# A change to a kernel

A Trainium2 kernel in Tile. Each change is traced through the code before it is run; then its result is given, and at the end why.

## The inputs

From the reference program:

~~~python
D_MODEL = 1024
BATCH = 1
SEQ = 512
DEPTH = 2
CTX_LEN = 256
GRID_W = 64
RMS_EPS = 1e-6
D_FF = 4 * D_MODEL
RW_HEADS = 8
RW_HEAD_DIM = 64
RW_WIDTH = RW_HEADS * RW_HEAD_DIM
RW_DECAY_RANK = 64
RW_ICLR_RANK = 64
RW_GATE_RANK = 128
RW_VRES_RANK = 32
RW_GN_EPS = 64e-5
RW_SPLIT = (RW_WIDTH, 2 * RW_WIDTH, 3 * RW_WIDTH,
            3 * RW_WIDTH + RW_DECAY_RANK,
            3 * RW_WIDTH + 2 * RW_DECAY_RANK,
            3 * RW_WIDTH + 2 * RW_DECAY_RANK + RW_ICLR_RANK,
            3 * RW_WIDTH + 2 * RW_DECAY_RANK + 2 * RW_ICLR_RANK)
RW_COLS = 3 * RW_WIDTH + 2 * RW_DECAY_RANK + 2 * RW_ICLR_RANK + RW_GATE_RANK
GLA_HEADS = 4
GLA_DK = 64
GLA_DV = 128
GLA_KW = GLA_HEADS * GLA_DK
GLA_VW = GLA_HEADS * GLA_DV
GLA_QKV_W = 2 * GLA_KW + GLA_VW
GLA_GATE_RANK = 16
GLA_TAU = 16.0
GLA_CHUNK = 64
GLA_SPLIT = (GLA_QKV_W, GLA_QKV_W + GLA_GATE_RANK, GLA_QKV_W + 2 * GLA_GATE_RANK)
GLA_COLS = GLA_QKV_W + 2 * GLA_GATE_RANK + GLA_VW
~~~

The reference program's inputs, by name, type and shape:

~~~text
x: float32 [1, 512, 1024]
c: float32 [1, 1024]
ctx: float32 [1, 256, 1024]
c_ctx: float32 [1024]
w_in: float32 [2, 1024, 5536]
rw_mu: float32 [2, 1920]
rw_w0: float32 [2, 2, 512]
rw_w_up: float32 [2, 2, 64, 512]
rw_a0: float32 [2, 2, 512]
rw_a_up: float32 [2, 2, 64, 512]
rw_g_up: float32 [2, 128, 512]
rw_k_k: float32 [2, 512]
rw_k_a: float32 [2, 512]
rw_r_k: float32 [2, 8, 64]
rw_gn_w: float32 [2, 512]
rw_gn_b: float32 [2, 512]
rw_vres_down: float32 [1, 512, 32]
rw_vres_up: float32 [1, 32, 512]
rw_vres_bias: float32 [1, 512]
rw_out: float32 [2, 512, 1024]
gla_conv: float32 [2, 3, 1024]
gla_alpha_up: float32 [2, 2, 16, 256]
gla_alpha_bias: float32 [2, 2, 256]
gla_norm_w: float32 [2, 128]
gla_out: float32 [2, 512, 1024]
merge_out: float32 [2, 1024, 1024]
mlp_w1: float32 [2, 1024, 4096]
mlp_w2: float32 [2, 4096, 1024]
ada_w: float32 [2, 1024, 6144]
ada_b: float32 [2, 6144]
norm_mix_pre: float32 [2, 1024]
norm_mix_post: float32 [2, 1024]
norm_ffn_pre: float32 [2, 1024]
norm_ffn_post: float32 [2, 1024]
~~~

## The kernel

This version passes the check below. Parts that the changes do not touch are left out, as marked.

~~~python
from collections import deque
from contextlib import ExitStack
import math
import numpy as np
import concourse.bass as bass
import concourse.tile as tile
from concourse import mybir
from concourse._compat import with_exitstack
F32 = mybir.dt.float32
F32R = mybir.dt.float32r
F16 = mybir.dt.float16
AF = mybir.ActivationFunctionType
ALU = mybir.AluOpType
PSUM = bass.MemoryType.PSUM
DRAM = bass.MemoryType.DRAM
P = 128
D = 1024
KT = 8
NCTX = 256
NLAT = 512
NT = NCTX + NLAT
NCH = NT // 64
L0 = NCTX
NL = 2
N_WIN = 44
NG = 3
# ... lines 27 to 32 left out
PAR_OFF = {}
_o = 0
for _n, _w in PAR_FIELDS:
    PAR_OFF[_n] = _o
    _o += _w
PAR_N = _o
# ... lines 39 to 45 left out
def constants():
# ... lines 47 to 53 left out
    same = (h[:, None] == h[None, :]).astype(np.float32)
# ... lines 55 to 64 left out
    for n in range(6):
        b = 1 << n
        same_b = i[:, None] // (2 * b) == j[None, :] // (2 * b)
        lo = same_b & ((i[:, None] // b) % 2 == 1) & ((j[None, :] // b) % 2 == 0)
# ... lines 69 to 77 left out
    for n, v in enumerate(VALS):
        c[:, C_VAL + n] = v
    return c, k
INPUTS = [
    ("xt", (P, KT, NT)), ("cc", (P, KT, 32)), ("const", (P, C_N)), ("masks", (P, M_N)), ("par", (P, NL, PAR_N)),
    ("ada", (NL, 3, KT, 4, P, 512)), ("win", (NL, N_WIN, P, D)), ("wout", (NL, 8, P, D)),
    ("wmrg", (NL, 8, P, D)), ("w1", (NL, 32, P, D)), ("w2", (NL, 4, 8, P, D)),
# ... lines 85 to 90 stand in the diff
    "nout": ((3, 2, 2), (2, 2, 1)),
    "cf": 0.5,
    "cg": 0.9,
    "la": 0.35,
    "ga": 0.5,
    "gb": 0.1,
    "dp": 0.65,
    "bf": 0.85,
    "f0": 0.1,
    "f1": 0.9,
# ... lines 101 to 108 stand in the diff
    "PE": (0.0, 190.0), "DVE": (0.0, 60.0), "ACT": (0.0, 60.0), "POOL": (0.0, 70.0), "SP": (0.0, 0.0),
}
WIN = 3413.0
WARM = 0.45
SLACK = 0.0
MODE = 2
AHEAD = 20.0
FORCE = None
GROUP = True
SPAN = 800e3
# ... lines 119 to 124 stand in the diff
        self.nodes = []
        self.clock = {e: 0.0 for e in ISSUE}
# ... lines 127 to 135 stand in the diff
        self.serial = {}
    def engine(self, key, eng):
        order = self
        class Engine:
            def __getattr__(self, op):
                fn = getattr(eng, op)
                def ask(*a, **k):
                    order.add(key, op, fn, a, k)
# ... lines 144 to 154 left out
        ps, pn = dims[0]
# ... lines 156 to 160 left out
        for _, m in ap.ap[1:]:
            n *= m
        return n
    def add(self, key, op, fn, a, k):
# ... lines 165 to 172 left out
        if key == "PE":
# ... lines 174 to 192 left out
            n["flow"] = min(n["flow"] * (n["cfg"][0] / 128.0) * (1.0 if n["cfg"][1] == 128 or lhs.dtype != F16 else 0.5), d)
            n["d"] = d
        elif key == "SP":
            n["d"] = 60.0
            b = 4.0
            for x in out.shape:
                b *= x
            n["bytes"] = b
        else:
# ... lines 202 to 208 stand in the diff
                    n["d"] = 90.0 + 0.85 * c
                elif op in ("tensor_copy", "tensor_scalar"):
                    n["d"] = 180.0 + 0.87 * c
                elif k.get("op") == ALU.pow:
# ... lines 213 to 216 left out
            else:
# ... lines 218 to 221 left out
                elif op == "tensor_copy" and onchip and all(x.tensor._space != PSUM for x in (out, *onchip)):
                    n["d"] = 150.0 + 0.53 * c
                else:
                    n["d"] = 150.0 + 1.05 * c
# ... lines 226 to 232 stand in the diff
                p["call"].append((fn, a, k))
                p["calls"] += 1
                p["d"] += n["d"]
                p["flow"] += n["flow"]
# ... lines 237 to 240 left out
    def depend(self):
        seen, banks = {}, {}
        for i, n in enumerate(self.nodes):
# ... lines 244 to 260 left out
            for r in n["w"]:
                ws, rs = seen.setdefault(r[0].name, ([], []))
# ... lines 263 to 265 left out
            for r in n["w"]:
                ws, rs = seen[r[0].name]
                inside = lambda q: r[1] <= q[1] and q[2] <= r[2] and r[3] <= q[3] and q[4] <= r[4]
                solid = n["eng"] != "PE"
                if solid:
                    ws[:] = [x for x in ws if not inside(x[1])]
                    rs[:] = [x for x in rs if not inside(x[1])]
                ws.append((i, r))
            for r in n["r"]:
                seen.setdefault(r[0].name, ([], []))[1].append((i, r))
            pre.discard(i)
            n["pre"] = pre
            n["post"] = []
        for i, n in enumerate(self.nodes):
# ... lines 280 to 288 stand in the diff
                t = r[0]
                if t._space != DRAM:
                    ts[t.name] = t
            n["tiles"] = ts
            for name, t in ts.items():
                left[name] = left.get(name, 0) + 1
                if name not in self.serial:
                    key = t.cap_key
                    kk = self.slots.setdefault(key, {"cap": t.bufs or t.tag_meta.bufs, "free": [], "used": 0, "next": {}, "n": {}, "t0": self.free0})
                    sub = "da" if name.startswith("da_") else ""
                    k = kk["n"].setdefault(sub, 0)
                    kk["next"].setdefault(sub, 0)
                    self.serial[name] = (key, k, sub)
                    kk["n"][sub] += 1
# ... lines 303 to 308 stand in the diff
        if FORCE is not None:
            self.force = FORCE.pop(0)
        for n in ns:
            want[n["i"]] = len(n["pre"])
            ready[n["i"]] = 0.0
            if not n["pre"]:
                cands[n["eng"]].append(n)
# ... lines 316 to 320 left out
        def slot_time(n):
            t, opens = 0.0, {}
            for name in n["tiles"]:
                if name not in self.alloc:
                    key, k, sub = self.serial[name]
# ... lines 326 to 338 left out
        def choose(e):
            c0 = self.clock[e]
            if FORCE is not None:
# ... lines 342 to 344 left out
                n = ns[q[0]]
                st = slot_time(n)
                if st is None:
                    return None
                s = max(c0, ready[n["i"]], st)
                if e == "PE" and n["cfg"] != self.cfg:
                    s = max(s, c0 + 93.0)
                if e == "ACT" and n["table"] is not None and n["table"] != self.table:
# ... lines 353 to 358 stand in the diff
                if st is None:
                    continue
                s = max(c0, r, st)
                if e == "PE":
                    if not n["dense"]:
                        s = max(c0, max(r + SLACK if r > 0 else 0.0, st))
                    if n["cfg"] != self.cfg:
                        s += 93.0
                if e == "ACT" and n["table"] is not None and n["table"] != self.table:
                    s += 1300.0
                best.append((s, n))
                if low is None or s < low:
                    low = s
            if low is None:
                return None
            tol = 100.0 if e == "PE" else AHEAD if e == "SP" else 20.0
            near = [x for x in best if x[0] <= low + tol]
# ... lines 376 to 381 stand in the diff
                m = ns[j]
                t = f + (ISSUE[n["eng"]][1] if m["eng"] != n["eng"] or n["eng"] == "SP" else 0.0)
                if t > ready[j]:
                    ready[j] = t
                    dirty.add(m["eng"])
        while done < len(ns):
# ... lines 388 to 390 left out
            es = [e for e in ISSUE if pick[e] is not None]
            if not es:
                raise RuntimeError("no node can be placed")
            e = min(es, key=lambda x: pick[x][0])
            s, n = pick[e]
            d = n["d"]
# ... lines 397 to 406 stand in the diff
                    self.alloc[name] = max(self.alloc[name], ends[vec["i"]] + 60.0)
                    fr = self.slots[self.serial[name][0]]["free"]
                    for q, y in enumerate(fr):
                        if y[1] == name:
                            fr[q] = (self.alloc[name], name)
                landed(vec, ends[vec["i"]])
                dirty |= set(ISSUE)
            if e == "DVE":
                vec = n
            self.clock[e] = f
            if e == "PE":
                self.cfg = n["cfg"]
# ... lines 419 to 426 stand in the diff
            if FORCE is not None:
                self.force[e].pop(0)
            out.append(n)
# ... lines 430 to 432 left out
            for name, t in n["tiles"].items():
                key, k, sub = self.serial[name]
                sl = self.slots[key]
                if name not in self.alloc:
                    self.alloc[name] = 0.0
                    sl["next"][sub] += 1
                    moved = True
                    if sl["used"] < sl["cap"]:
                        sl["used"] += 1
                    else:
# ... lines 443 to 449 stand in the diff
                dirty |= set(ISSUE)
            landed(n, f)
            for j in n["post"]:
                m = ns[j]
                want[j] -= 1
                if not want[j]:
                    cands[m["eng"]].append(m)
                    dirty.add(m["eng"])
# ... lines 458 to 475 left out
    def rank(self):
        ns = self.nodes
# ... lines 478 to 495 left out
        for _, n in sorted(enumerate(out), key=lambda x: (x[1]["s"], x[0])):
# ... lines 497 to 503 left out
def hybrid_kernel(ctx: ExitStack, tc: tile.TileContext, A: dict, out: bass.AP):
    nc = tc.nc
    od = Order(tc)
    pe, act, dve, pool, sp = (od.engine(k, e) for k, e in (
        ("PE", nc.tensor), ("ACT", nc.scalar), ("DVE", nc.vector), ("POOL", nc.gpsimd), ("SP", nc.sync)))
    cst = ctx.enter_context(tc.tile_pool(name="cst", bufs=1))
    prm = ctx.enter_context(tc.tile_pool(name="prm", bufs=1))
    smw = ctx.enter_context(tc.tile_pool(name="smw", bufs=1))
    wp = ctx.enter_context(tc.tile_pool(name="wp", bufs=3))
    hp = ctx.enter_context(tc.tile_pool(name="hp", bufs=8))
    sml = ctx.enter_context(tc.tile_pool(name="sml", bufs=2))
    dps = ctx.enter_context(tc.tile_pool(name="dps", bufs=1, space=PSUM))
    mps = ctx.enter_context(tc.tile_pool(name="mps", bufs=2, space=PSUM))
    ips = ctx.enter_context(tc.tile_pool(name="ips", bufs=2, space=PSUM))
    cps = ctx.enter_context(tc.tile_pool(name="cps", bufs=2, space=PSUM))
# ... lines 519 to 526 left out
    C = cst.tile([P, C_N], F32, name="C")
    sp.dma_start(out=C, in_=A["const"])
    PR = prm.tile([P, NL, PAR_N], F32, name="PR")
    sp.dma_start(out=PR, in_=A["par"])
# ... lines 531 to 533 left out
    SC = prm.tile([P, KT, 32], F32, name="SC")
    MT = [prm.tile([P, 6, KT, 2], F32, name=f"MT{i}") for i in range(NL)]
    AB = [prm.tile([P, 4, KT, 2], F32, name=f"AB{i}") for i in range(NL)]
    sp.dma_start(out=CC, in_=A["cc"])
# ... lines 538 to 541 left out
    ident = C[:, C_ID:C_ID + 128]
    ones = C[:, C_ONE:C_ONE + 1]
# ... lines 544 to 571 left out
    def mm(o, a, b, start=True, stop=True):
        pe.matmul(o, lhsT=a, rhs=b, start=start, stop=stop)
    STREAMS = (("l", L0, NLAT), ("c", 0, NCTX))
    class Ring:
        n = 0
        def tile(self, shape, dt, name, tag=None):
            pl, t = ((mps, "d"), (ips, "i"), (cps, "c"))[self.n % 3]
            self.n += 1
            return pl.tile(shape, dt, name=name, tag=t)
    ops = Ring()
    class One:
        def __init__(self, tag):
            self.tag = tag
# ... lines 585 to 590 stand in the diff
            i = q if c is None else c
            (hp_, ht, hb), (lp_, lt, lb) = slots[2 * q:2 * q + 2] if slots else ((wp, f"wh{i}", 2), (wp, f"wl{i}", 2))
            raw = wp.tile([P, 4, 128], F32, name="wr", tag=f"wr{i}", bufs=2)
            sp.dma_start(out=raw, in_=src.rearrange("p (k m) -> p k m", k=KT)[:, 4 * q:4 * q + 4])
            hi = hp_.tile([P, 4, 128], F32R, name="wh", tag=ht, bufs=hb)
            lo = lp_.tile([P, 4, 128], F32R, name="wl", tag=lt, bufs=lb)
            act.activation(out=hi, in_=raw, func=AF.Copy)
            lo_eng[q].tensor_tensor(out=lo, in0=raw, in1=hi.bitcast(F32), op=ALU.subtract)
            halves.append((hi, lo))
        return halves
    def dense_q(ps, w, acts, s, o, n):
        for q, (hi, lo) in enumerate(w):
            for k in range(4):
                ah, al = acts[k + 4 * q]
# ... lines 605 to 608 left out
    def dense(w, acts, streams, pl=ops, ps=None):
        if ps is None:
            ps = {}
            for s, o, n in streams:
                ps[s] = pl.tile([P, 512], F32, name="d")[:, 0:n]
        for q, (hi, lo) in enumerate(w):
            for s, o, n in streams:
                for k in range(4):
                    ah, al = acts[k + 4 * q]
                    for wi, (wt, at) in enumerate(((hi, ah), (hi, al), (lo, ah))):
                        mm(ps[s], wt[:, k, :], at[:, o:o + n], start=(q == 0 and k == 0 and wi == 0),
                           stop=(q == len(w) - 1 and k == 3 and wi == 2))
        return ps
    def dense_g(w, acts, streams, pl):
        ps = {}
        for s, o, n in streams:
            ps[s] = pl.tile([P, 512], F32, name="d")[:, 0:n]
        for q, (hi, lo) in enumerate(w):
            for s, o, n in streams:
                for k in range(4):
                    ah, al = acts[k + 4 * q]
# ... lines 630 to 639 left out
    def alloc_hl(tags, pl=hp):
        hi = pl.tile([P, NT], F32R, name="sh", tag=tags[0], bufs=8)
        lo = pl.tile([P, NT], F32R, name="sl", tag=tags[1], bufs=8)
        return hi, lo
    def split_into(hl, src, o, n, lo_eng):
        hi, lo = hl
        act.activation(out=hi[:, o:o + n], in_=src[:, o:o + n], func=AF.Copy)
        lo_eng.tensor_tensor(out=lo[:, o:o + n], in0=src[:, o:o + n], in1=hi.bitcast(F32)[:, o:o + n], op=ALU.subtract)
    def split(tags, src, o, n, pl=hp, lo_eng=pool):
# ... lines 649 to 651 left out
    def ada_steps(l, b0, pl, tag, bufs):
        acc = prm.tile([P, 512], F32, name="acc", tag="acc", bufs=1)
        for k in range(KT):
            for u in range(4):
                raw = pl.tile([P, 4, 128], F32, name="wa", tag=tag, bufs=bufs)
                sp.dma_start(out=raw, in_=A["ada"][l, b0 // 2, k, u].rearrange("p (g m) -> p g m", g=4))
                ps = ips.tile([P, 512], F32, name="da", tag="i")[:, 0:128]
                for g in range(4):
                    mm(ps[32 * g:32 * g + 32, :], SC[:, k, :], raw[:, g])
                au = acc[:, 128 * u:128 * u + 128]
                if k == 0:
                    act.activation(out=au, in_=ps, func=AF.Copy)
                else:
                    dve.tensor_tensor(out=au, in0=au, in1=ps, op=ALU.add)
                if k < KT - 1 or u < 3:
                    yield
        pt = ips.tile([P, 4, 4, 32], F32, name="da", tag="i")
        for s in range(4):
            mm(pt[:, s].rearrange("p g r -> p (g r)"), acc[:, 128 * s:128 * s + 128], ident)
        ob = PAR_OFF["adab"]
        for g in range(4):
            b, hf = divmod(g, 2)
            j0 = 4 * hf
            ab = PR[:, l, ob + 8 * (b0 + b) + j0:ob + 8 * (b0 + b) + j0 + 4]
            dve.tensor_tensor(
                out=MT[l][:, b0 + b, j0:j0 + 4, :], in0=pt[:, :, g, 0:2],
                in1=ab.unsqueeze(2).to_broadcast([P, 4, 2]), op=ALU.add)
        for w in {0: (0,), 2: (1,), 4: (2, 3)}[b0]:
            ada_mod(l, w)
        yield
# ... lines 682 to 689 left out
    SI = {"l": 0, "l2": 0, "c": 1}
    GROUPS = (("l", L0, 256), ("l2", L0 + 256, 256), ("c", 0, NCTX))
    def tok_tiles(streams):
        return [t for s, o, n in streams for t in range(o // 128, (o + n) // 128)]
    def rstd_a(S, streams, scale, eps, ps_pool, rb):
        nh = 2
        tt = tok_tiles(streams)
        pc = ps_pool.tile([P, 512], F32, name="d", tag="d")
# ... lines 698 to 705 left out
        act.activation(out=rb[:, 128 * lo_t:128 * hi_t].rearrange("p (n c) -> p n c", c=64),
                       in_=rnv.unsqueeze(2).to_broadcast([P, nh * (hi_t - lo_t), 64]), func=AF.Copy)
        return rb
    def rstd_b(rb, streams, ps_pool, use):
        for s, o, n in streams:
            b = ps_pool.tile([P, 512], F32, name="d", tag="d")
            for t in range(o // 128, (o + n) // 128):
                mm(b[:, 128 * t - o:128 * t - o + 128], rb[:, 128 * t:128 * t + 128], ident)
            use(s, o, n, b[:, 0:n])
# ... lines 715 to 738 stand in the diff
        yield
        b = psp.tile([P, 512], F32, name="d", tag="d")
        for t in range(nt):
            mm(b[:, 128 * t:128 * t + 128], rn[:, t:t + 1].to_broadcast([P, 128]), ident)
        return b[:, 0:n]
    CHAIN, PAIRS = CFG["ch"], CFG["pa"]
    def mod_out(t, j, l, which, grp, acts):
        s, o, n = grp
        hi, lo = acts[j]
        b = MT[l][:, 0 if which == 0 else 3, j, SI[s]:SI[s] + 1]
        act.activation(out=hi[:, o:o + n], in_=t, func=AF.Identity, bias=b)
        dve.scalar_tensor_tensor(out=lo[:, o:o + n], in0=t, scalar=b, in1=hi.bitcast(F32)[:, o:o + n],
                                 op0=ALU.add, op1=ALU.subtract)
# ... lines 752 to 758 stand in the diff
                                     in1=bc, op0=ALU.mult, op1=ALU.mult)
            (pool if j % 2 else dve).tensor_tensor(out=xs[j][:, o:o + n], in0=xs[j][:, o:o + n], in1=t, op=ALU.add)
            if store_x is not None:
                store_x(j, xs[j], o, n)
# ... lines 763 to 769 stand in the diff
            dve.scalar_tensor_tensor(out=t, in0=xs[j][:, o:o + n], scalar=AB[l2][:, which2, j, si:si + 1],
                                     in1=bc, op0=ALU.mult, op1=ALU.mult)
            mod_out(t, j, l2, which2, grp, ac)
    def weave(dd, dw, chains, offs, then=()):
        steps = [f for g in dd for f in g] + [f for g in dw for f in g]
        nt = len(dd[0])
        at = {}
        for gi, ch in enumerate(chains):
            lim = nt * len(dd) + len(dw[0]) * gi if dw else 999
# ... lines 779 to 786 stand in the diff
                if p == at_p:
                    f()
    def evac_perm(eng_fn, dst, src, perm):
# ... lines 790 to 794 left out
    HS = [slice(0, 64), slice(64, 128)]
# ... lines 796 to 798 left out
    def first_tiles(l, acts, pss, s):
        tiles = [(pss[0], None, "", 12), (pss[1], mps, "d", 13), (pss[2], ips, "i", 14)]
        tiles = [t for t in tiles if l == 0 or s == "l" or t[3] != 14]
        n = NLAT if s == "l" else NCTX
        o = L0 if s == "l" else 0
        for q in range(2):
            for ps, pl, tag, m in tiles:
                if q == 0:
                    pl = pl or (D0 if s == "l" else D1)
                    ps[s] = pl.tile([P, 512], F32, name="d", tag=tag)[:, 0:n]
                (hi, lo), = load_w(A["win"][l, m], None, (dve, pool), (q,))
                for k in range(4):
                    ah, al = acts[k + 4 * q]
                    for wi, (wt, at) in enumerate(((hi, ah), (hi, al), (lo, ah))):
                        mm(ps[s], wt[:, k, :], at[:, o:o + n], start=(q == 0 and k == 0 and wi == 0),
                           stop=(q == 1 and k == 3 and wi == 2))
    def mixer(l, acts, adas, pre, early):
        full = l == 0
# ... lines 817 to 821 left out
        grp = mx.enter_context(tc.tile_pool(name=f"grp{l}", bufs=1))
# ... lines 823 to 825 left out
        def G(shape, tag, bufs, dt=F32, name=None):
            return grp.tile(shape, dt, name=name or tag, tag=tag, bufs=bufs)
# ... lines 828 to 833 left out
        def win(m, streams, evac, c=0):
# ... lines 835 to 1043 left out
        def rw_B(X, gi, dense=None):
# ... lines 1045 to 1101 left out
        def inverse(ab, need):
# ... lines 1103 to 1168 left out
            pt = I((P, 8, 64))
# ... lines 1170 to 1181 left out
        def rw_C(X, gi):
            u = X["U"][gi]
            need = full or gi > 0
            ar, ab, tk, yi, zs, E = (u[n] for n in ("ar", "ab", "tk", "yi", "zs", "E"))
            za = G([P, 8, 2, 64], "ZA", 1)
            for d in range(2):
                g = (gi, BORDER[gi])[d]
                for h in range(2):
                    dve.tensor_copy(out=za[VS_[h], 4 * d:4 * d + 4, h, :], in_=X["VT"][g][VS_[h]])
            if gi + 1 < NG:
                nzs = X["U"].setdefault(gi + 1, {})["zs"] = G([P, 8, 2, 64], "ZS", 2)
# ... lines 1193 to 1198 stand in the diff
                pre = G([P, 2, 64], "pre", 1)
                act.activation(out=pre[HS[0]], in_=pp[HS[0], :, 0], func=AF.Copy)
                dve.tensor_copy(out=pre[HS[1]], in_=pp[HS[1], :, 1])
                yield
                pq = cps.tile([P, 2, 64], F32, name="c", tag="c")
                for d in range(2):
                    mm(pq[:, d], fl(yi[:, cc[d]]), pre[:, d])
                act.activation(out=za[0:64, sl, 0, :], in_=pq[0:64], func=AF.Copy)
                dve.tensor_copy(out=za[64:128, sl, 1, :], in_=pq[64:128])
                yield
# ... lines 1209 to 1225 stand in the diff
                    X["y"] = T("y")
                y = X["y"]
                for d in range(2):
                    g = (gi, BORDER[gi])[d]
                    joint = gi == 0
                    if d == 0 or not joint:
                        py = cps.tile([P, 4, 2, 64], F32, name="c", tag="c")
# ... lines 1233 to 1244 left out
                    for h in range(2):
                        hs = HS[h]
# ... lines 1247 to 1381 left out
        def gla_A2(X, gi):
# ... lines 1383 to 1387 left out
            for d in range(2):
# ... lines 1389 to 1409 left out
                pt = M((P, 4, 128))
# ... lines 1411 to 1418 left out
        def gla_C(X, gi):
            u = X["U"][gi]
            need = full or gi > 0
            z, qs, kt, E = u["z"], u["qs"], u["kt"], u["E"]
# ... lines 1423 to 1426 left out
            if gi + 1 < NG:
                nz_ = X["U"].setdefault(gi + 1, {})["z"] = G([P, 8, 2, 128], "AR", 2, name="GZ")
            for st in range(4):
                if gi == NG - 1 and st == 3:
                    continue
                if st % 2 == 0:
                    pu = cps.tile([P, 2, 2, 128], F32, name="c", tag="c")
                    for s2 in range(2):
                        if gi == NG - 1 and st + s2 == 3:
                            continue
                        for d in range(2):
# ... lines 1438 to 1450 stand in the diff
                for d in range(2):
                    g = (gi, BORDER[gi])[d]
                    if gi == 0 and d == 0:
                        continue
                    po = cps.tile([P, 4, 128], F32, name="c", tag="c")
                    for c in range(4):
                        fs = (c, 4 + c) if gi == 0 else (4 * d + c,)
                        for h in range(2):
                            for i, f in enumerate(fs):
# ... lines 1460 to 1465 left out
        def gla_fin(X):
# ... lines 1467 to 1473 left out
            c0 = 4 * gs_[0]
# ... lines 1475 to 1482 left out
            for g in gs_:
                dve.tensor_tensor(out=Os[g], in0=Os[g], in1=rn[:, 4 * g:4 * g + 4].unsqueeze(2).to_broadcast([P, 4, 128]), op=ALU.mult)
                yield
                pt = M((P, 4, 2, 64))
# ... lines 1487 to 1628 left out
        ya = [YA[4 + hd] for hd in range(4)]
        wo = [load_w(A["wout"][l, m], None, (dve, dve), (1,), m % 2) for m in range(2)]
        od.flush()
        mx.close()
        return ya, wo
# ... lines 1634 to 1640 stand in the diff
        PD = (pool, dve)
        with ExitStack() as mx:
            bp = mx.enter_context(tc.tile_pool(name=f"bp{l}", bufs=8))
# ... lines 1644 to 1652 stand in the diff
                    two, ms_ = ms_[:2], ms_[2:]
                    ws = [load_w(srcs[m], None, PD) for m in two]
                    gs = [dense_g(w, acts, st, ops) for w in ws]
                    pss = []
                    for q in range(2):
                        for g in gs:
                            for _ in range(4 * len(st)):
                                next(g)
                    for m, g in zip(two, gs):
                        try:
                            next(g)
                        except StopIteration as e:
# ... lines 1665 to 1677 stand in the diff
                    late["h"] = [alloc_hl(("ah", "al")) for _ in range(8)]
                return late["h"]
            mh = []
            for m in range(8):
                w = wo[m] if m < len(wo) else load_w(A["wout"][l, m], None, PD, (1,), m % 2)
                ps = dense(w, ya, st, ops)
                res = []
                for src, pl, t in ((odr[l][m], acc, "a"), (gdr[l][8 + m], xp, "x")):
                    g = pl.tile([P, NT], F32, name="g", tag=t)
                    sp.dma_start(out=g[:, o0:NT], in_=src[:, o0:NT])
                    res.append(g)
                g = res[1]
                for s, o, n in st:
# ... lines 1691 to 1707 stand in the diff
                    if m not in hid:
                        hid[m] = alloc_hl(("bh", "bl"), bp)
                    o, n = min(x[1] for x in sts), sum(x[2] for x in sts)
                    t = tp.tile([P, n], F32, name="t", tag="t", bufs=3)
                    for s, o1, n1 in sts:
                        act.activation(out=t[:, o1 - o:o1 - o + n1], in_=ps[s], func=AF.Relu)
                        dve.tensor_tensor(out=t[:, o1 - o:o1 - o + n1], in0=t[:, o1 - o:o1 - o + n1], in1=ps[s], op=ALU.mult)
                    hi, lo = hid[m]
                    act.activation(out=hi[:, o:o + n], in_=t, func=AF.Copy)
                    pool.tensor_tensor(out=lo[:, o:o + n], in0=t, in1=hi.bitcast(F32)[:, o:o + n], op=ALU.subtract)
                def ev_o(m, ps, sts):
                    for s, o, n in sts:
                        if c == 0:
                            act.activation(out=ac[m][:, o:o + n], in_=ps[s], func=AF.Copy)
                        else:
# ... lines 1723 to 1744 stand in the diff
    def ada_list(*which):
        r = []
        for l, b0 in which:
            g = ada_steps(l, b0, wp, "wa", 1)
            r += [("a", g)] * (4 * KT)
        return r
    with tc.tile_pool(name="ini", bufs=1) as ini:
        xs = []
        for j in range(KT):
# ... lines 1754 to 1790 stand in the diff
    acts, pre, early = out_mlp(0, False, ya, wo)
    ya, wo = mixer(1, acts, ada_list((1, 2), (1, 4)), pre, early)
    out_mlp(1, True, ya, wo)
def _layout(inputs):
    f = {k: np.asarray(v) for k, v in inputs.items()}
# ... lines 1796 to 1800 left out
    cc = np.zeros((P, KT, 32), np.float32)
# ... lines 1802 to 1823 left out
    wi = f["w_in"]
    ald = 1920 + 1024
    wi = np.concatenate([wi[:, :, 0:ald + 32], np.zeros((NL, D, 96), np.float32), wi[:, :, ald + 32:]], 2)
    a["win"] = tile_w(wi).reshape(NL, N_WIN, P, D)
    a["wout"] = tile_w(np.concatenate([f["rw_out"], f["gla_out"]], 1)).reshape(NL, 8, P, D)
    a["wmrg"] = tile_w(f["merge_out"]).reshape(NL, 8, P, D)
    a["w1"] = tile_w(f["mlp_w1"]).reshape(NL, 32, P, D)
    w2 = f["mlp_w2"].reshape(NL * 4, D, D)
    a["w2"] = tile_w(w2).reshape(NL, 4, 8, P, D)
# ... lines 1833 to 1859 left out
~~~

## The check

Each version is built for the chip and then run in the instruction-level simulator with its race detector on. The run must end, and the outputs must be finite and agree with the reference within bounds. A version can fail by a data race, a semaphore race, a deadlock, NaN or inf, wrong values, a read of memory that it has not written, or a refusal by the build. The simulator fills memory that was never written with NaN and refuses most reads of bytes that still belong to an earlier tile. Tile gives a tile its slot at its first write; tiles of one tag take their slots in the order in which the code first writes them, while other ready work may be reordered; a deadlock over slots is found when the kernel is built.

## Change 1, to the kernel above

~~~diff
--- before.py
+++ after.py
@@ -85,6 +85,7 @@
     ("wup", (NL, P, 512)), ("aup", (NL, P, 512)), ("gup", (NL, P, 512)),
     ("vdn", (P, 128)), ("vup", (32, 512)), ("alu", (NL, 32, 512)),
 ]
+SB = 6
 CFG = {
     "nfill": ((2, 2, 0, 2, 2, 0, 2, 2, 0, 2, 2, 0, 2, 1, 1, 0, 0, 0, 0), (2, 3, 0, 2, 2, 1, 2, 2, 0, 2, 2, 0, 1, 0, 0, 1, 0, 0, 0)),
     "nada": ((2,) * 12 + (0,) * 7, (2,) * 8 + (0,) * 11),
@@ -101,8 +102,8 @@
     "bn": 19,
     "w0": 0.3,
     "om": ((-1, 1, 2, 5, 6), (-1, 1, 2, 5, 6)),
-    "oe": ((-1, 1, 2, 9, 10), (-1, 1, 2, 5, 7)),
-    "ch": (0,),
+    "oe": ((-1, 1, 2, 5, 6), (-1, 1, 2, 5, 6)),
+    "ch": (0, 4),
     "pa": (0, 2, 4, 6),
 }
 ISSUE = {
@@ -119,6 +120,9 @@
 MIX = 0.0
 LATE = 50e3
 LATEF = 50e3
+HOLD = 1e9
+HYST = 0.0
+SEG = [dict(LATE=1e6, LATEF=1e6), dict(LATE=20e3, LATEF=20e3), {}, {}, {}]
 class Order:
     def __init__(self, tc):
         self.tc = tc
@@ -127,9 +131,10 @@
         self.dma = 0.0
         self.flow, self.win, self.sum, self.slow, self.lost = deque(), 0, 0.0, False, 0.0
         self.cfg = None
-        self.table = None
+        self.table = 0
         self.alloc = {}
         self.slots = {}
+        self.live = {}
         self.free0 = 0.0
         self.last = {}
         self.end_of = {}
@@ -202,7 +207,7 @@
             c = max(w(out), max([w(x) for x in ins if x.ap and len(x.ap) > 1], default=0))
             onchip = [x for x in ins if hasattr(x.tensor, "cap_key")]
             if key == "ACT":
-                n["d"] = 150.0 + 0.87 * c
+                n["d"] = 175.0 + 0.87 * c + (100.0 if any(isinstance(k.get(x), bass.AP) for x in ("bias", "scale")) and c > 64 else 0.0)
                 n["table"] = 1 if k.get("func") == AF.Ln else 0 if k.get("func") in (AF.Exp, AF.Tanh) else None
             elif key == "POOL":
                 if op == "memset":
@@ -226,7 +231,7 @@
         if key == "PE":
             n["kind"] = (n["cfg"], str(lhs.dtype), op, n["w"][0][0].cap_key if n["w"] else None)
             n["calls"] = 1
-            n["fill"] = bool(n["w"]) and str(n["w"][0][0].cap_key).startswith("d1")
+            n["fill"] = n["dense"] and bool(n["w"]) and str(n["w"][0][0].cap_key).startswith("d1")
             n["side"] = bool(n["w"]) and n["w"][0][0].name.startswith("da_")
             p = self.nodes[-1] if self.nodes else None
             if GROUP and p is not None and p.get("kind") == n["kind"] and p["calls"] < (3 if lhs.dtype == F32R else 4 if n["dense"] else 16):
@@ -280,9 +285,12 @@
             for j in n["pre"]:
                 self.nodes[j]["post"].append(i)
     def flush(self):
+        if SEG:
+            globals().update(SEG.pop(0))
         self.depend()
         ns = self.nodes
-        left, members = {}, {}
+        left, parts = {}, {r[0].name for n in ns for r in n["w"] if r[0].dtype == F32R}
+        used = {r[0].name for n in ns for r in n["r"] if n["eng"] == "PE" or r[0].name not in parts}
         for n in ns:
             ts = {}
             for r in n["w"] + n["r"]:
@@ -303,6 +311,10 @@
                 elif left[name] == 1:
                     kk = self.slots[t.cap_key]
                     kk["free"] = [x for x in kk["free"] if x[1] != name]
+                    self.live.pop(name, None)
+        for name, sl in self.live.items():
+            sl["free"].append((self.alloc[name], name))
+        self.live = {}
         want, cands = {}, {e: [] for e in ISSUE}
         ready = {}
         self.rank()
@@ -353,6 +365,8 @@
                     s = max(s, c0 + 1300.0)
                 return s, n
             best, low = [], None
+            if e == "SP":
+                c0 = max(c0, self.dma - HOLD)
             for n in cands[e]:
                 r = ready[n["i"]]
                 st = slot_time(n)
@@ -376,6 +390,8 @@
             if e == "PE" and self.cold(low):
                 d = [x for x in best if x[0] <= low + tol and x[1]["flow"] >= 0.7 * x[1]["d"]]
                 near = d or near
+            if e == "PE" and HYST:
+                return min(near, key=lambda x: x[1]["prio"][1] + (HYST if x[1]["cfg"] != self.cfg else 0.0))
             return min(near, key=lambda x: x[1]["prio"])
         def landed(n, f):
             for j in n["post"]:
@@ -397,10 +413,10 @@
             if e == "PE":
                 d *= self.run_pe(s, n["flow"], d)
             if e == "DVE" and n["two"] and self.clock["POOL"] > s + 100.0:
-                d += 0.9 * min(d, self.clock["POOL"] - s)
+                d += min(1.6 * d, 0.615 * (self.clock["POOL"] - s))
             f = s + d
             if e == "POOL" and vec is not None and vec["two"] and self.clock["DVE"] > s + 50.0:
-                x = 0.9 * min(self.clock["DVE"] - s, d)
+                x = min(1.6 * (self.clock["DVE"] - s), 0.615 * d)
                 self.clock["DVE"] += x
                 ends[vec["i"]] += x
                 for name in vec["tiles"]:
@@ -419,8 +435,8 @@
             elif e == "ACT" and n["table"] is not None:
                 self.table = n["table"]
             if e == "SP":
-                self.dma = max(self.dma, s + 1300.0) + n["bytes"] / 200.0
-                f = self.dma + 700.0
+                self.dma = max(self.dma, s + 1300.0) + n["bytes"] / 395.0
+                f = self.dma + 1000.0
             n["s"] = s
             ends[n["i"]] = f
             cands[e].remove(n)
@@ -443,7 +459,9 @@
                         sl["free"].remove(min(sl["free"]))
                 self.alloc[name] = max(self.alloc[name], f + ISSUE[e][1])
                 left[name] -= 1
-                if not left[name]:
+                if not left[name] and name not in used and "_grp" not in str(key):
+                    self.live[name] = sl
+                elif not left[name]:
                     sl["free"].append((self.alloc[name], name))
                     moved = True
             if moved:
@@ -585,6 +603,7 @@
         def tile(self, shape, dt, name, tag=None):
             return dps.tile(shape, dt, name=name, tag=self.tag, bufs=1)
     D0, D1 = One("d0"), One("d1")
+    CB = ({"l": D0, "l2": D0, "c": D1}, {"l": D0, "l2": D1})
     def load_w(src, slots=None, lo_eng=(pool, pool), qs=(0, 1), c=None):
         halves = []
         for q in qs:
@@ -715,24 +734,24 @@
     def sum_sq(pl, xs, grp, cuts, eng=pool, psp=ops):
         s, o, n = grp
         nt = n // 128
-        parts = []
+        pc = None
         for j in range(KT):
             x = xs[j][:, o:o + n]
             if j in cuts:
-                S = pl.tile([P, n], F32, name="S", tag="S", bufs=6)
+                S = pl.tile([P, n], F32, name="S", tag="S", bufs=SB)
                 act.activation(out=S, in_=x, func=AF.Square)
-                parts.append(S)
             else:
                 q = pl.tile([P, n], F32, name="q", tag="q", bufs=2)
                 act.activation(out=q, in_=x, func=AF.Square)
-                eng.tensor_tensor(out=parts[-1], in0=parts[-1], in1=q, op=ALU.add)
+                eng.tensor_tensor(out=S, in0=S, in1=q, op=ALU.add)
+            if j + 1 in cuts or j == KT - 1:
+                if pc is None:
+                    pc = psp.tile([P, 512], F32, name="d", tag="d")
+                for t in range(nt):
+                    mm(pc[:, t:t + 1], S[:, 128 * t:128 * t + 128], ones, start=(j + 1 == min(cuts[1:], default=KT) and t == 0),
+                       stop=(j == KT - 1 and t == nt - 1))
             if j == 5 and cuts is CHAIN:
                 yield
-        pc = psp.tile([P, 512], F32, name="d", tag="d")
-        for i, S in enumerate(parts):
-            for t in range(nt):
-                mm(pc[:, t:t + 1], S[:, 128 * t:128 * t + 128], ones, start=(i == 0 and t == 0),
-                   stop=(i == len(parts) - 1 and t == nt - 1))
         rn = sml.tile([P, 12], F32, name="rn", tag="rn")
         dve.tensor_scalar(out=rn[:, 0:nt], in0=pc[:, 0:nt], scalar1=1.0 / D, scalar2=1e-6, op0=ALU.mult, op1=ALU.add)
         pool.tensor_tensor(out=rn[:, 0:nt], in0=rn[:, 0:nt], in1=MH.to_broadcast([P, nt]), op=ALU.pow)
@@ -752,7 +771,7 @@
     def post_mod(pl, ms, l, which, grp, xs, store_x, l2, which2, acts):
         s, o, n = grp
         si = SI[s]
-        bc = yield from sum_sq(pl, ms, grp, CHAIN)
+        bc = yield from sum_sq(pl, ms, grp, CHAIN, psp=CB[l][s])
         for j in range(KT):
             t = pl.tile([P, n], F32, name="u", tag="u", bufs=3)
             dve.scalar_tensor_tensor(out=t, in0=ms[j][:, o:o + n], scalar=AB[l][:, which, j, si:si + 1],
@@ -763,7 +782,7 @@
         yield
         if acts is None:
             return
-        bc = yield from sum_sq(pl, xs, grp, PAIRS)
+        bc = yield from sum_sq(pl, xs, grp, PAIRS, psp=CB[l][s])
         ac = acts()
         for j in range(KT):
             t = pl.tile([P, n], F32, name="u", tag="u", bufs=3)
@@ -779,8 +798,9 @@
             for off in offs:
                 at.setdefault(min(nt * (gi + 1) + off, lim), []).append(ch)
         for p in range(max(len(steps), max(at) + 1)):
-            for ch in at.get(p, ()):
-                next(ch, None)
+            for chs in at.get(p, ()):
+                for ch in chs:
+                    next(ch, None)
             if p < len(steps):
                 steps[p]()
             for at_p, f in then:
@@ -1193,6 +1213,11 @@
             for st in range(4):
                 cc = (st, 7 - st)
                 sl = slice(st, 8 - st, 7 - 2 * st)
+                if not (gi == NG - 1 and st == 3):
+                    zse = G([P, 2, 64], "zse", 1)
+                    for d in range(2):
+                        for h in range(2):
+                            act.activation(out=zse[HS[h], d], in_=zs[HS[h], cc[d], h, :], func=AF.Copy, scale=E[HS[h], cc[d]:cc[d] + 1])
                 pp = cps.tile([P, 2, 2, 64], F32, name="c", tag="c")
                 for d in range(2):
                     mm(fl(pp[:, d]), fl(ar[:, cc[d], 1:3]), fl(zs[:, cc[d]]))
@@ -1209,17 +1234,17 @@
                 if gi == NG - 1 and st == 3:
                     continue
                 if st < 3:
-                    nz, ns = zs, slice(st + 1, 7 - st, 5 - 2 * st)
+                    nz, ns = zs, (st + 1, 6 - st)
                 else:
-                    nz, ns = nzs, slice(0, 8, 7)
+                    nz, ns = nzs, (0, 7)
                 pr = cps.tile([P, 2, 2, 64], F32, name="c", tag="c")
-                gs = G([P, 2, 64], "gs", 2)
                 for d in range(2):
                     mm(fl(pr[:, d]), tk[:, cc[d]], fl(za[:, cc[d]]))
-                for h in range(2):
-                    hs = HS[h]
-                    dve.tensor_tensor(out=gs[hs], in0=pr[hs, :, h], in1=zs[hs, sl, h, :], op=ALU.add)
-                    dve.tensor_tensor(out=nz[hs, ns, h, :], in0=gs[hs], in1=E[hs, sl].unsqueeze(2).to_broadcast([64, 2, 64]), op=ALU.mult)
+                for d in range(2):
+                    for h in range(2):
+                        hs = HS[h]
+                        dve.scalar_tensor_tensor(out=nz[hs, ns[d], h, :], in0=pr[hs, d, h], scalar=E[hs, cc[d]:cc[d] + 1],
+                                                 in1=zse[hs, d], op0=ALU.mult, op1=ALU.add)
                 yield
             if need:
                 if "y" not in X:
@@ -1438,13 +1463,15 @@
                             c = st + s2 if d == 0 else 3 - st - s2
                             mm(pu[0:64, s2, d], kt[64:128, 4 * d + (c - 1) % 4, 0:64], z[64:128, 4 * d + c, 0])
                             mm(pu[64:128, s2, d], kt[0:64, 4 * d + c, 64:128], z[0:64, 4 * d + c, 1])
-                sl = slice(st, 8 - st, 7 - 2 * st)
-                nz, ns = (z, slice(st + 1, 7 - st, 5 - 2 * st)) if st < 3 else (nz_, slice(0, 8, 7))
-                gs = G([P, 2, 128], "Q", 2, name="gs2")
-                for h in range(2):
-                    hs = HS[h]
-                    dve.tensor_tensor(out=gs[hs], in0=pu[hs, st % 2], in1=z[hs, sl, h, :], op=ALU.add)
-                    dve.tensor_tensor(out=nz[hs, ns, h, :], in0=gs[hs], in1=E[hs, sl].unsqueeze(2).to_broadcast([64, 2, 128]), op=ALU.mult)
+                cc = (st, 7 - st)
+                nz, ns = (z, (st + 1, 6 - st)) if st < 3 else (nz_, (0, 7))
+                ze = G([P, 2, 128], "Q", 2, name="ze")
+                for d in range(2):
+                    for h in range(2):
+                        hs = HS[h]
+                        act.activation(out=ze[hs, d], in_=z[hs, cc[d], h, :], func=AF.Copy, scale=E[hs, cc[d]:cc[d] + 1])
+                        dve.scalar_tensor_tensor(out=nz[hs, ns[d], h, :], in0=pu[hs, st % 2, d], scalar=E[hs, cc[d]:cc[d] + 1],
+                                                 in1=ze[hs, d], op0=ALU.mult, op1=ALU.add)
                 yield
             Os = X["Os"]
             if need:
@@ -1634,7 +1661,9 @@
     def out_mlp(l, last, ya, wo):
         full = l == 0
         st = STREAMS if full else STREAMS[:1]
-        groups = GROUPS if full else GROUPS[:2]
+        groups = STREAMS if full else GROUPS[:2]
+        halves = [GROUPS[:2], GROUPS[2:]] if full else [[g] for g in GROUPS[:2]]
+        nf = 3 if full else 5
         o0 = 0 if full else L0
         n0 = NT - o0
         eng = lambda j: (pool, dve)[j % 2]
@@ -1644,9 +1673,6 @@
             acc = mx.enter_context(tc.tile_pool(name=f"acc{l}", bufs=8))
             xp = mx.enter_context(tc.tile_pool(name=f"xp{l}", bufs=8))
             tp = mx.enter_context(tc.tile_pool(name=f"tp{l}", bufs=2))
-            nt = 4 if full else 5
-            hslots = [[(hp, t, 8) for t in ("ah", "al", "ah", "al")]] * (nt - 1) + [None]
-            bslots = [None] + [[(bp, t, 8) for t in ("bh", "bl", "bh", "bl")]] * 2
             def body(srcs, acts, evac, ms_, pair=False):
                 ms_ = list(ms_)
                 if pair:
@@ -1665,13 +1691,10 @@
                             evac(m, e.value, st)
                 for m in ms_:
                     evac(m, dense(load_w(srcs[m], None, PD), acts, st), st)
-            def held(srcs, acts, evac, ms_, slots):
-                ws = {}
-                def one(i, m, g):
-                    if m not in ws:
-                        ws[m] = load_w(srcs[m], slots[i], PD)
-                    evac(m, dense(ws[m], acts(), [g]), [g])
-                return [[(lambda i=i, m=m, g=g: one(i, m, g)) for i, m in enumerate(ms_)] for g in groups]
+            def passes(srcs, acts, evac, ms_):
+                def one(m, g):
+                    evac(m, dense(load_w(srcs[m], None, PD), acts(), [g]), [g])
+                return [[(lambda m=m, g=g: one(m, g)) for m in ms_] for g in groups]
             late, pre = {}, [{}, {}, {}]
             def new_h():
                 if "h" not in late:
@@ -1691,17 +1714,16 @@
                     dve.scalar_tensor_tensor(out=g[:, o:o + n], in0=g[:, o:o + n], scalar=1.0, in1=ps[s], op0=ALU.add, op1=ALU.mult)
                 dve.tensor_tensor(out=res[0][:, o0:NT], in0=res[0][:, o0:NT], in1=res[1][:, o0:NT], op=ALU.add)
                 mh.append(split(("bh", "bl"), res[0], o0, n0, bp, lo_eng=dve))
+            ms = [acc.tile([P, NT], F32, name="a", tag="a") for _ in range(8)]
+            def ev_mrg(m, ps, sts):
+                for s, o, n in sts:
+                    act.activation(out=ms[m][:, o:o + n], in_=ps[s], func=AF.Copy)
+            wm = [A["wmrg"][l, m] for m in range(8)]
             xs = []
             for j in range(8):
                 x = xp.tile([P, NT], F32, name="x", tag="x")
                 sp.dma_start(out=x[:, o0:NT], in_=(A["xt"] if l == 0 else xdr[0])[:, j, o0:NT])
                 xs.append(x)
-            ms = [acc.tile([P, NT], F32, name="a", tag="a") for _ in range(8)]
-            def ev_mrg(m, ps, sts):
-                for s, o, n in sts:
-                    act.activation(out=ms[m][:, o:o + n], in_=ps[s], func=AF.Copy)
-            wm = [A["wmrg"][l, m] for m in range(8)]
-            body(wm, mh, ev_mrg, range(8 - nt), True)
             for c in range(4):
                 hid = {}
                 def ev_h(m, ps, sts):
@@ -1723,22 +1745,23 @@
                             dve.tensor_tensor(out=ac[m][:, o:o + n], in0=ac[m][:, o:o + n], in1=ps[s], op=ALU.add)
                 w1 = [A["w1"][l, 8 * c + m] for m in range(8)]
                 if c == 0:
-                    weave(held(wm, lambda: mh, ev_mrg, range(8 - nt, 8), hslots), held(w1, new_h, ev_h, range(3), bslots),
-                          [post_mod(tp, ms, l, 1, g, xs, None, l, 2, new_h) for g in groups], CFG["om"][l])
+                    weave(passes(wm, lambda: mh, ev_mrg, range(8)), passes(w1, new_h, ev_h, range(nf)),
+                          [[post_mod(tp, ms, l, 1, g, xs, None, l, 2, new_h) for g in gs] for gs in halves], CFG["om"][l])
                     h = late.pop("h")
                     ac = [acc.tile([P, NT], F32, name="a", tag="a") for _ in range(8)]
-                body(w1, h, ev_h, range(3 if c == 0 else 0, 8))
+                body(w1, h, ev_h, range(nf if c == 0 else 0, 8))
                 w2 = [A["w2"][l, c, m] for m in range(8)]
                 hd = [hid[m] for m in range(8)]
-                body(w2, hd, ev_o, range(8 - nt if c == 3 else 8))
+                if c < 3:
+                    body(w2, hd, ev_o, range(8))
             def store_x(j, x, o, n):
                 if last:
                     sp.dma_start(out=out[:, j, o - L0:o - L0 + n], in_=x[:, o:o + n])
                 else:
                     sp.dma_start(out=xdr[0][:, j, o:o + n], in_=x[:, o:o + n])
-            weave(held(w2, lambda: hd, ev_o, range(8 - nt, 8), hslots), [],
-                  [post_mod(tp, ac, l, 3, g, xs, store_x, l + 1, 0, None if last else new_h) for g in groups], CFG["oe"][l],
-                  () if last else ((18, lambda: first_tiles(l + 1, late["h"], pre, "l")), (22, lambda: first_tiles(l + 1, late["h"], pre, "c"))))
+            weave(passes(w2, lambda: hd, ev_o, range(8)), [],
+                  [[post_mod(tp, ac, l, 3, g, xs, store_x, l + 1, 0, None if last else new_h) for g in gs] for gs in halves], CFG["oe"][l],
+                  () if last else ((16, lambda: first_tiles(l + 1, late["h"], pre, "l")), (22, lambda: first_tiles(l + 1, late["h"], pre, "c"))))
             early = {} if last else {8: load_w(A["win"][l + 1, 8], c=0)}
             od.flush()
             return late.get("h"), pre, early
@@ -1754,37 +1777,63 @@
             x = ini.tile([P, NT], F32, name=f"xi{j}")
             sp.dma_start(out=x, in_=A["xt"][:, j, :])
             xs.append(x)
-        ag = ada_steps(0, 0, ini, "ra", 28)
-        next(ag)
-        def scaled(g):
-            s, o, n = g
-            bc = yield from sum_sq(ini, xs, g, CHAIN, dve, ops)
-            for j in range(KT):
-                dve.tensor_tensor(out=xs[j][:, o:o + n], in0=xs[j][:, o:o + n], in1=bc, op=ALU.mult)
-        gs = [scaled(g) for g in GROUPS]
+        gs = [sum_sq(ini, xs, g, CHAIN, dve, ops) for g in GROUPS]
+        bcs = ini.tile([P, NT], F32, name="bc")
         for _ in range(3):
-            for _ in range(4):
-                next(ag)
-            for g in gs:
-                next(g, None)
-        for _ in ag:
-            pass
+            for i, g in enumerate(gs):
+                try:
+                    next(g)
+                except StopIteration as e:
+                    o, n = GROUPS[i][1:]
+                    act.activation(out=bcs[:, o:o + n], in_=e.value, func=AF.Copy)
+        acts = [alloc_hl(("ah", "al")) for _ in range(8)]
+        pre = [{}, {}, {}]
+        ws = []
+        ob = PAR_OFF["adab"]
+        for u in range(4):
+            ps = cps.tile([P, 512], F32, name="da", tag="c")[:, 0:128]
+            for k in range(KT):
+                raw = ini.tile([P, 4, 128], F32, name="ra", tag="ra", bufs=26)
+                sp.dma_start(out=raw, in_=A["ada"][0, 0, k, u].rearrange("p (g m) -> p g m", g=4))
+                for g in range(4):
+                    mm(ps[32 * g:32 * g + 32, :], SC[:, k, :], raw[:, g], start=(k == 0), stop=(k == KT - 1))
+            au = prm.tile([P, 512], F32, name="acc", tag="acc", bufs=1)[:, 0:128]
+            act.activation(out=au, in_=ps, func=AF.Copy)
+            pt = cps.tile([P, 4, 4, 32], F32, name="da", tag="c")[:, 0]
+            mm(pt.rearrange("p g r -> p (g r)"), au, ident)
+            dve.tensor_tensor(
+                out=MT[0][:, 0:2, u:8:4, :], in0=pt.rearrange("p (b h) r -> p b h r", b=2)[:, :, :, 0:2],
+                in1=PR[:, 0, ob:ob + 16].rearrange("p (b h v) -> p b h v", b=2, h=2)[:, :, :, u:u + 1].to_broadcast([P, 2, 2, 2]), op=ALU.add)
+            o = PAR_OFF["npre_m"]
+            dve.scalar_tensor_tensor(out=AB[0][:, 0, u:8:4], in0=MT[0][:, 1, u:8:4], scalar=1.0,
+                                     in1=PR[:, 0, o + u:o + 8:4].unsqueeze(2).to_broadcast([P, 2, 2]), op0=ALU.add, op1=ALU.mult)
+            if u == 0:
+                ws = [load_w(A["win"][0, m], [(ini, t, 6) for t in ("ih", "il", "ih", "il")], (pool, dve)) for m in (12, 13, 14)]
+            for j in (u, 4 + u):
+                for s, o, n in STREAMS:
+                    dve.tensor_tensor(out=xs[j][:, o:o + n], in0=xs[j][:, o:o + n], in1=bcs[:, o:o + n], op=ALU.mult)
+                for s, o, n in STREAMS:
+                    hi, lo = acts[j]
+                    x = xs[j][:, o:o + n]
+                    sc, sh = AB[0][:, 0, j, SI[s]:SI[s] + 1], MT[0][:, 0, j, SI[s]:SI[s] + 1]
+                    act.activation(out=hi[:, o:o + n], in_=x, func=AF.Identity, scale=sc, bias=sh)
+                    dve.tensor_scalar(out=x, in0=x, scalar1=sc, scalar2=sh, op0=ALU.mult, op1=ALU.add)
+                    (pool if j >= 4 else dve).tensor_tensor(out=lo[:, o:o + n], in0=x, in1=hi.bitcast(F32)[:, o:o + n], op=ALU.subtract)
+            for s, o, n in STREAMS:
+                for i, w in enumerate(ws):
+                    if u == 0:
+                        pl, tag = ((D0 if s == "l" else D1, ""), (mps, "d"), (ips, "i"))[i]
+                        pre[i][s] = pl.tile([P, 512], F32, name="d", tag=tag)[:, 0:n]
+                    for q in range(2):
+                        ah, al = acts[4 * q + u]
+                        hi, lo = w[q]
+                        for wi, (wt, at) in enumerate(((hi, ah), (hi, al), (lo, ah))):
+                            mm(pre[i][s], wt[:, u, :], at[:, o:o + n], start=(u == 0 and q == 0 and wi == 0),
+                               stop=(u == 3 and q == 1 and wi == 2))
         for o in range(0, M_N, M_N // 3):
             mt = wp.tile([P, 512], F32, name="mt", tag="wr1", bufs=2)[:, 0:M_N // 3]
             sp.dma_start(out=mt, in_=A["masks"][:, o:o + M_N // 3])
             dve.tensor_copy(out=MK[:, o:o + M_N // 3], in_=mt)
-        acts = [alloc_hl(("ah", "al")) for _ in range(8)]
-        pre = [{}, {}, {}]
-        for g in STREAMS:
-            s, o, n = g
-            for j in range(KT):
-                hi, lo = acts[j]
-                x = xs[j][:, o:o + n]
-                sc, sh = AB[0][:, 0, j, SI[s]:SI[s] + 1], MT[0][:, 0, j, SI[s]:SI[s] + 1]
-                act.activation(out=hi[:, o:o + n], in_=x, func=AF.Identity, scale=sc, bias=sh)
-                dve.tensor_scalar(out=x, in0=x, scalar1=sc, scalar2=sh, op0=ALU.mult, op1=ALU.add)
-                (pool if j % 2 else dve).tensor_tensor(out=lo[:, o:o + n], in0=x, in1=hi.bitcast(F32)[:, o:o + n], op=ALU.subtract)
-            first_tiles(0, acts, pre, s)
         early = {4: load_w(A["win"][0, 4], c=0)}
         od.flush()
     ya, wo = mixer(0, acts, ada_list((0, 2), (0, 4), (1, 0)), pre, early)
~~~

### Trace

**Step 1. Hunks in order.**
1. `SB = 6`, the `bufs` of tag "S".
2. `"oe"` offsets change; `"ch"` becomes (0, 4), so `CHAIN` has two cuts.
3. `HOLD`, `HYST`, `SEG`: constants of the ordering model.
4. `self.table = 0`, new `self.live`.
5. ACT cost and PE `fill` flag: model only.
6. `flush`: `SEG.pop(0)`, the sets `parts` and `used`, `live` carried to the next flush.
7. `HOLD`/`HYST` branches, DVE/POOL/DMA costs.
8. The modelled slot release is withheld for tiles not in `used`.
9. `CB`: PSUM tags d0/d1 of `dps` (bufs=1) per stream.
10. `sum_sq`: matmuls into `pc` move inside the j loop, with new start/stop.
11. `post_mod` uses `psp=CB[l][s]`.
12. `weave` takes lists of chains.
13. `rw_C`: new tile `zse`, fused state update. `gla_C`: the same with `ze`.
14. `out_mlp`: `groups`, `halves`, `nf`; `held` replaced by `passes`; `ms` and `xs` swap places; new weaves; `first_tiles` at 16.
15. `ini`: `bcs`, inline ada in `cps`, held `ws` (tags ih/il, bufs 6), `pre` accumulated over u.

**Step 2. `sum_sq` flags.** For `CHAIN`=(0,4), matmuls run at j=3 and j=7. `min(cuts[1:])`=4, so start is set at j=3, t=0 only. For `PAIRS`, they run at j=1,3,5,7 with start at j=1, t=0. The Trainium skill, "PSUM — Partial Sum Buffer", states that a start clears the written-bits of the whole bank on the quadrants that the matmul writes (here all four) and that later matmuls overwrite where the bit is clear. So column 1 is overwritten at j=3 and both columns add at j=7. No other group opens in `pc`'s bank meanwhile. The sums are complete.

**Step 3. d0/d1 ownership.** Can `bc` lose its slot? With bufs=1 the next tile waits for the release of the previous one. In layer 0, chains l and l2 advance together, and `pc` is now taken at j=3, before the `yield` at j=5.
- First advance: pc_l, then pc_l2.
- Second: l finishes pc_l (j=6,7) and forms `rn`; then l2 does so. pc_l does not depend on pc_l2.
- Third: b_l, its use, then b_l2.
- Fourth: pc_l' and pc_l2', each complete with `rn`. Fifth: b_l', b_l2'.

Each tile is releasable without its successor, provided the issue order does not put pc_l2's first matmul on PE ahead of pc_l's last. `slot_time` gates that; its body and the emission in `flush` are left out.

**Step 4. Weave timing, layer 0.** `nt`=8 and `dd` has 16 steps. In "om", `lim` is 16 for the l half and 19 for c.
- The l half advances at 7, 9, 10, 13, 14. At p=7, `ms[7]` is unwritten, but that advance reads only j≤5. The advance at 9 reads j=6,7 after step 7.
- c advances at 15, 17, 18, 19, 19. Its w1 steps begin at 16+3=19, and chains run before `steps[p]()`, so `new_h` is written first.

In "oe", c advances at 15, 17, 18, 21, 22, and the loop runs to 22. `first_tiles` "l" at 16 follows b_l2' (p=14) and holds d0 into the mixer. c uses d1, and `first_tiles` "c" at 22 follows b_c'. In layer 1, l uses D0 and l2 uses D1; `lim` is 16 and 21, with l2's w1 steps at 21. All reads follow their writes.

**Step 5. SBUF tags in `out_mlp`.** `hid` (bh/bl, 8) is first written at step 16, after the last read of `mh` at step 15. The `new_h` tiles take ah/al at p=14; weights no longer use those tags. `ac` waits for `ms`, whose last reader is the c chain at p=18. For c=3, `passes(w2…range(8))` adds each stream once, through the `else` branch of `ev_o`. The removed `held` takes its weight-slot waits with it.

**Step 6. State updates.** Old form: (pr+zs)·E. New form: pr·E + zs·E. The old slices give (st+1, 6−st) and (0,7), which match the new tuples. `zse` is written on both halves and both d before the read, and is skipped exactly where `continue` skips the reader. One PSUM tensor input is used, and the scalar and `in1` share partitions `hs`. Both forms agree.

**Step 7. Inline ada, accumulation.** Four groups g write `ps[32g:32g+32]` in one bank, each starting at k=0. The same skill page says groups in different quadrants of a bank are independent, so the interleaved k loop accumulates correctly. `au` covers the 128 columns read.

**Step 8. Inline ada, indices.** The old code put `pt[:, s, g]` into `MT[b, 4*hf+s]`. The new code puts g=(b,h) into j=u+4h through `u:8:4`. The bias index `8b+4h+u` matches `(b h v)`. `AB[0][:,0]` replaces `ada_mod(0,0)`, whose body is left out; the form (1+MT[1])·npre_m uses scale row 1 and shift row 0, consistent with `mod_out`. For u=0..3, j covers (0,4), (1,5), (2,6), (3,7), and the matmul for that u reads exactly `acts[u]` and `acts[4+u]`.

**Step 9. PSUM slots in `ini`.** The Ring hands out six tiles: pc in mps, ips, cps, then b in mps, ips, cps. All are released after `rn` or the `bcs` copy. The third `next` raises StopIteration, and the three groups cover columns 0..767 of `bcs`. `pre` then holds d0, d1, both mps slots and both ips slots. `ps` and `pt` rotate over the two cps slots, and each is consumed at once. That makes 8 banks with no cycle. `ws` needs 6 hi and 6 lo tiles, which equals bufs 6.

**Step 10. Space in `ini`, per partition.**
- Old: xs 24 KiB, ra 28×2=56, S 6, q 2, total 88.
- New: 24, ra 52, ih+il 24, bcs 3, S 6, q 2, total 111 KiB.
- Alongside: hp 16×3=48. wp holds wr 8, wh/wl 16 and wa 2, total 26.

The sum is 185 KiB before cst, prm, smw and sml, whose sizes are left out. About 23 KiB remain under roughly 208. The total cannot be formed, and this margin stays open.

**Step 11. Model bookkeeping.** `SEG` has five entries for five flushes: ini, mixer, out_mlp, mixer, out_mlp. `pre`, `early` and `wo` tiles are written but not read by their consumer in their own flush, so they go to `live` and keep their modelled slot. For the ah/al tiles of `acts`, PE reads them in the same flush through `pre`, and the next flush removes their free entry. The model only reorders along `depend` edges; Tile still generates the semaphores.

**Step 12. Weighing.** No printed line yields a race, an unwritten read or a wrong index. Two points stay open: SBUF room in `ini` and a slot cycle on d0 under reordering. The riskiest new access is the shared accumulation into `pc`, closed by `start=(j + 1 == min(cuts[1:], default=KT) and t == 0)`. The forecast is a pass.

Verdict before the run: it passes the check (chance of passing: 66 in 100).

### Result

The version passed the check.

## Why change 1 passed

A near version deadlocked:

~~~text
DeadlockException: Deadlock detected!
Tile wh_19050 (needed by I-20828, InstActivation from kernel.py::515) is waiting for a slot of tag 'wh0' of pool 'wp' (bufs=2); all of that tag's slots are held by wh_13772, wh_13775.
Tile d_19044 (needed by I-20837, InstMatmult from kernel.py::515) is waiting for a slot of tag 'd0' of pool 'dps' (bufs=1); all of that tag's slots are held by d_13704.
Tile wr_19185 (needed by I-20876, InstDMACopy from kernel.py::515) is waiting for a slot of tag 'wr1' of pool 'wp' (bufs=2); all of that tag's slots are held by wr_19136, wr_19139.
If the tiles on a line above must be live at the same time, raise bufs= for their tag or give some of them another tag.
[cut]
~~~

From that version to this one:

~~~diff
--- before.py
+++ after.py
@@ -104,5 +104,5 @@
     "om": ((-1, 1, 2, 5, 6), (-1, 1, 2, 5, 6)),
     "oe": ((-1, 1, 2, 5, 6), (-1, 1, 2, 5, 6)),
-    "ch": (0,),
+    "ch": (0, 4),
     "pa": (0, 2, 4, 6),
 }
@@ -290,5 +290,6 @@
         self.depend()
         ns = self.nodes
-        left, used = {}, {r[0].name for n in ns for r in n["r"]}
+        left, parts = {}, {r[0].name for n in ns for r in n["w"] if r[0].dtype == F32R}
+        used = {r[0].name for n in ns for r in n["r"] if n["eng"] == "PE" or r[0].name not in parts}
         for n in ns:
             ts = {}
~~~

The weakest place was the cross-flush slot bookkeeping in `Order.flush`. `load_w` writes `hi` on ACT, then reads it at once in `lo_eng[q].tensor_tensor(out=lo, in0=raw, in1=hi.bitcast(F32), ...)`. The `early` and `wo` weights are loaded just before `od.flush()`, and their matmuls come in the next flush.

The near version built `used` from every read, so that subtract marked `wh` as used. Its modelled slot was then freed instead of entering `self.live`. The `early` call passes `c=0`, so its two halves share the tag `wh0`, and in the model the second half could take the slot just freed from the first. The next flush strikes only free entries that still stand, so the model could emit another `load_w` on the tag while Tile still held both slots. The message fits: wh_19050 waits for 'wh0' (bufs=2), held by wh_13772 and wh_13775, whose much lower numbers likely mark tiles of an earlier flush. d_19044 likewise waits on d_13704 in 'd0'; `pre` is a likely holder.

The rule comes from the code and the message: the model may let another tile take a slot only after the real last access, read or write, of the tile that holds it, or the emitted order can wait on a slot whose release stands behind it. The line that keeps it is `used = {... if n["eng"] == "PE" or r[0].name not in parts}`: an F32R tile written in the flush counts only when PE reads it.

The near version also had `"ch": (0,)`, which opens `pc` after the `yield`; the two differences were not run apart. The pass settles nothing about the chip.

The trace in hindsight. The forecast was right. Step 11 decided it: `early` and `wo` tiles "go to `live` and keep their modelled slot". It did not quote the `used` line or notice that the `lo` subtract reads `hi`, the case `parts` exists for. Step 12 ranked `pc` accumulation as riskiest; the near run points to slot order.

Step 4 holds on recount: c "advances at 15, 17, 18, 21, 22, and the loop runs to 22" is right, and no number elsewhere failed recount. 

Steps 3, 8 and 10 rested on left-out lines (`slot_time`, `ada_mod`, pool sizes). The pass settles SBUF room in `ini` and the d0 cycle for this schedule.

To carry over. When a kernel's own ordering model decides that a tile is finished from the reads seen in one flush, list every reader of tiles carried into the next flush. A helper read such as the hi/lo subtract must not free the modelled slot.
